# A change to a kernel

A Trainium2 kernel in Tile for eight cores. Each change is traced through the code before it is run; then its result is given, and at the end why.

## The inputs

From the reference program:

~~~python
D_MODEL = 2048
BATCH = 1
SEQ = 512
DEPTH = 2
EXPAND = 2
D_INNER = EXPAND * D_MODEL
CONV_K = 4
EPS = 1e-6
LRU_WIDTH = D_INNER // 2
LRU_BLOCKS = 16
LRU_BLOCK = LRU_WIDTH // LRU_BLOCKS
LRU_C = 8.0
MLSTM_WIDTH = D_INNER - LRU_WIDTH
MLSTM_HEADS = 4
MLSTM_DV = MLSTM_WIDTH // MLSTM_HEADS
MLSTM_DQK = MLSTM_DV // 2
MLSTM_CHUNK = 64
MLSTM_GATE_IN = MLSTM_HEADS * (2 * MLSTM_DQK + MLSTM_DV)
EVEN_IN = LRU_WIDTH + MLSTM_WIDTH + D_INNER
SSD_HEADDIM = 64
SSD_HEADS = D_INNER // SSD_HEADDIM
SSD_GROUPS = 8
SSD_HPG = SSD_HEADS // SSD_GROUPS
SSD_STATE = 128
SSD_CHUNK = 128
SSD_CONV_DIM = D_INNER + 2 * SSD_GROUPS * SSD_STATE
SSD_IN = D_INNER + SSD_CONV_DIM + SSD_HEADS
N_EVEN = (DEPTH + 1) // 2
N_ODD = DEPTH // 2
kernel_name = "hybrid_rglru_mlstm_ssd_trunk"
~~~

The reference program's inputs, by name, type and shape, before any split over the cores:

~~~text
x: bfloat16 [1, 512, 2048]
e_norm: bfloat16 [1, 2048]
e_w_in: bfloat16 [1, 2048, 8192]
e_conv_l_w: bfloat16 [1, 4, 2048]
e_conv_l_b: bfloat16 [1, 2048]
e_lru_wa: bfloat16 [1, 16, 128, 128]
e_lru_ba: bfloat16 [1, 2048]
e_lru_wx: bfloat16 [1, 16, 128, 128]
e_lru_bx: bfloat16 [1, 2048]
e_lru_lam: bfloat16 [1, 2048]
e_conv_m_w: bfloat16 [1, 4, 2048]
e_conv_m_b: bfloat16 [1, 2048]
e_w_q: bfloat16 [1, 4, 512, 256]
e_w_k: bfloat16 [1, 4, 512, 256]
e_w_v: bfloat16 [1, 4, 512, 512]
e_w_o: bfloat16 [1, 4, 512, 512]
e_w_if: bfloat16 [1, 4096, 8]
e_b_if: bfloat16 [1, 8]
e_m_norm: bfloat16 [1, 4, 512]
e_w_out: bfloat16 [1, 4096, 2048]
o_norm: bfloat16 [1, 2048]
o_w_in: bfloat16 [1, 2048, 10304]
o_conv_w: bfloat16 [1, 4, 6144]
o_conv_b: bfloat16 [1, 6144]
o_dt_bias: bfloat16 [1, 64]
o_a_log: bfloat16 [1, 64]
o_d_skip: bfloat16 [1, 64]
o_gnorm: bfloat16 [1, 4096]
o_w_out: bfloat16 [1, 4096, 2048]
final_norm: bfloat16 [2048]
~~~

## The kernel

This version passes the check below. Parts that the changes do not touch are left out, as marked.

~~~python
from contextlib import ExitStack
import concourse.bass as bass
from concourse import mybir
from concourse.masks import make_identity
BF = mybir.dt.bfloat16
F32 = mybir.dt.float32
I32 = mybir.dt.int32
ACT = mybir.ActivationFunctionType
ALU = mybir.AluOpType
GROUP = [list(range(8))]
C8 = ("core_a", "core_b", "hbm")
C4 = ("core_a", "core_b")
EPS = 1e-6
# ... lines 14 to 38 left out
def kernel(tc, ins, outs):
    nc = tc.nc
    out = outs[0]
    V, S, G, PE, SP = nc.vector, nc.scalar, nc.gpsimd, nc.tensor, nc.sync
    H = 256
    with ExitStack() as es:
        con = es.enter_context(tc.sbuf_pool(name="con", bufs=1))
        wp = es.enter_context(tc.sbuf_pool(name="wp", bufs=1))
        st_ = es.enter_context(tc.sbuf_pool(name="state", bufs=1))
        ex = es.enter_context(tc.sbuf_pool(name="exch", bufs=1))
        tmp = es.enter_context(tc.sbuf_pool(name="tmp", bufs=2))
        psa = es.enter_context(tc.psum_pool(name="psa", bufs=3))
        psb = es.enter_context(tc.psum_pool(name="psb", bufs=3))
        psc = es.enter_context(tc.psum_pool(name="psc", bufs=2))
        tags = {"f1": ([128, H], F32, 4), "f2": ([128, 512], F32, 9), "b2": ([128, 512], BF, 9)}
        def T(tag, shape=None, dt=None):
            sh, d, n = tags[tag]
            return tmp.tile(shape or sh, dt or d, name=tag, tag=tag, bufs=n)
# ... lines 57 to 59 left out
        send = [ex.tile([1, H], F32, name=f"send{h}") for h in range(2)]
        recv = [ex.tile([8, H], F32, name=f"recv{h}") for h in range(2)]
        xg = [ex.tile([128, 4096], BF, name=f"xg{h}") for h in range(2)]
        parts = [ex.tile([128, 8, H], BF, name=f"part{i}") for i in range(2)]
        og0 = [ex.tile([128, 2064], BF, name=f"og{i}") for i in range(2)]
        xm_raw = og0[0][:].rearrange("p (m s) -> p m s", m=4)
        yT = og0[1][:, 0:2048].rearrange("p (m s) -> p m s", m=4)
        cc = es.enter_context(tc.collective(replica_groups=GROUP, sems=20,
                                            shared_outs=[t[:] for t in [r1, grecv] + recv + xg + og0]))
        sem_i = [0]
        def bcast(dst, src, acq, block=False, **kw):
            sem = cc.sems[sem_i[0]]
            sem_i[0] += 1
            inc = cc.remote_dma_broadcast_einops(dst, src, remote_sem=sem, **kw)
            cc.wait_inc(sem, inc, acquire=acq, block_collective=block)
        pid = SP.partition_id()
        p256 = SP.snap(pid * 256)
# ... lines 77 to 87 stand in the diff
        V.memset(onesb[:], 1.0)
        onesf = con.tile([128, 256], F32, name="onesf")
        V.memset(onesf[:], 1.0)
        tri = con.tile([128, 128], BF, name="tri")
        G.memset(tri[:], 1.0)
        G.affine_select(out=tri[:], in_=tri[:], pattern=[[1, 128]], compare_op=ALU.is_ge, fill=0.0, base=0,
                        channel_multiplier=-1)
        mneg = con.tile([128, 128], F32, name="mneg")
        G.memset(mneg[:], 0.0)
        G.affine_select(out=mneg[:], in_=mneg[:], pattern=[[1, 128]], compare_op=ALU.is_ge, fill=-1e30, base=0,
                        channel_multiplier=-1)
        mnegb = con.tile([128, 128], BF, name="mnegb")
        V.tensor_copy(mnegb[:], mneg[:])
        mhalf = con.tile([128, 2], F32, name="mhalf")
        V.memset(mhalf[:], -0.5)
        cst = con.tile([128, 4], F32, name="cst")
        V.memset(cst[:, 0:1], EPS)
        V.memset(cst[:, 1:2], LN_HALF)
        V.memset(cst[:, 2:3], 1.0)
        V.memset(cst[:, 3:4], 4 * EPS)
        epsc, lnhc, onec = cst[:, 0:1], cst[:, 1:2], cst[:, 2:3]
        pidx = con.tile([16, 1], I32, name="pidx")
        G.iota(pidx[:], pattern=[[1, 1]], base=0, channel_multiplier=1)
        pod = con.tile([16, 1], I32, name="pod")
        V.tensor_scalar(pod[:], pidx[:], 1, None, ALU.bitwise_and)
        podf = con.tile([16, 1], F32, name="podf")
        V.tensor_copy(podf[:], pod[:])
        self_ = con.tile([16, 128], F32, name="selF")
# ... lines 116 to 121 stand in the diff
        win0 = ins["e_w_in"][0].rearrange("(k p) n -> p k n", p=128)
        hcol = SP.snap((pid // 2) * 512 + 2048)
        hcol2 = SP.snap((pid // 2) * 512 + 2304)
        SP.dma_start(out=wxm[:, 0:8, 0:256], in_=win0[:, 0:8, bass.ds(hcol, 256)])
        SP.dma_start(out=wxm[:, 8:16, 0:256], in_=win0[:, 8:16, bass.ds(hcol, 256)])
        SP.dma_start(out=wxm[:, 0:8, 256:512], in_=win0[:, 0:8, bass.ds(hcol2, 256)])
# ... lines 128 to 154 stand in the diff
        wk = wp.tile([128, 4, 256], BF, name="wk")
        wv = wp.tile([128, 4, 512], BF, name="wv")
        wo = wp.tile([128, 4, 256], BF, name="wo")
        wa = wp.tile([128, 2, 128], BF, name="wa")
        wx = wp.tile([128, 2, 128], BF, name="wx")
        mine128, oth128 = SP.snap(par * 128), SP.snap(128 - par * 128)
        mine256, oth256 = SP.snap(par * 256), SP.snap(256 - par * 256)
        SP.dma_start(out=wa[:], in_=ins["e_lru_wa"][0].rearrange("b i j -> i b j"))
        SP.dma_start(out=wx[:], in_=ins["e_lru_wx"][0].rearrange("b i j -> i b j"))
        vv = ins["e_w_v"][0, 0].rearrange("(k p) n -> p k n", p=128)
        SP.dma_start(out=wv[:, :, 0:256], in_=vv[:, :, bass.ds(mine256, 256)])
        SP.dma_start(out=wv[:, :, 256:512], in_=vv[:, :, bass.ds(oth256, 256)])
        for wt, nm in ((wq, "e_w_q"), (wk, "e_w_k")):
            src = ins[nm][0, 0].rearrange("(k p) n -> p k n", p=128)
            SP.dma_start(out=wt[:, :, 0:128], in_=src[:, :, bass.ds(mine128, 128)])
            SP.dma_start(out=wt[:, :, 128:256], in_=src[:, :, bass.ds(oth128, 128)])
        wif8 = con.tile([128, 4, 8], BF, name="wif8")
        wifsrc = ins["e_w_if"][0]
        SP.dma_start(out=wif8[:, 0, :], in_=wifsrc[bass.ds(p128, 128), :])
        SP.dma_start(out=wif8[:, 1, :], in_=wifsrc[bass.ds(SP.snap(pid * 128 + 1024), 128), :])
        SP.dma_start(out=wif8[:, 2:4, :],
                     in_=wifsrc[bass.ds(SP.snap(pid * 256 + 2048), 256), :].rearrange("(t p) g -> p t g", p=128))
        SP.dma_start(out=wo[:], in_=ins["e_w_o"][0, 0].rearrange("(k p) n -> p k n", p=128))
        for k in range(0, 16, 8):
            SP.dma_start(out=wz0[:, k:k + 8, 0:256], in_=win0[:, k:k + 8, bass.ds(zl, 256)])
            SP.dma_start(out=wz0[:, k:k + 8, 256:512], in_=win0[:, k:k + 8, bass.ds(zm, 256)])
        bif = con.tile([128, 2], BF, name="bif")
        hid = SP.snap(pid // 2)
        bifs = ins["e_b_if"]
        SP.dma_start(out=bif[:, 0:1], in_=bifs[0:1, bass.ds(hid, 1)].to_broadcast([128, 1]))
        SP.dma_start(out=bif[:, 1:2], in_=bifs[0:1, bass.ds(SP.snap(hid + 4), 1)].to_broadcast([128, 1]))
        xown = T("f2", [128, 4, 256], BF)
        SP.dma_start(out=xown[:], in_=ins["x"][0].rearrange("(t p) d -> p t d", p=128)[:, :, bass.ds(p256, 256)])
        wout0 = wp.tile([128, 4, 2048], BF, name="wout0")
        SP.dma_start(out=wout0[:, 0:2, :],
                     in_=ins["e_w_out"][0, bass.ds(p256, 256), :].rearrange("(k p) n -> p k n", p=128))
        SP.dma_start(out=wout0[:, 2:4, :],
                     in_=ins["e_w_out"][0, bass.ds(SP.snap(pid * 256 + 2048), 256), :].rearrange(
                         "(k p) n -> p k n", p=128))
        wxbc = wp.tile([128, 16, 768], BF, name="wB")
        win1 = ins["o_w_in"][0].rearrange("(k p) n -> p k n", p=128)
        scol = (SP.snap(pid * 512 + 4096), SP.snap(pid * 128 + 8192), SP.snap(pid * 128 + 9216))
        for k in range(0, 16, 8):
# ... lines 198 to 212 stand in the diff
            for b in range(blocks):
                PE.transpose(p[:, b, 0:r], rows[0:r, b * 128:(b + 1) * 128], ident[0:r, 0:r])
            V.tensor_copy(dst[:], p[:, :, 0:r])
            return dst
        ve = con.tile([128, 1, 16], F32, name="ve")
# ... lines 218 to 239 stand in the diff
            if rr[0] % 2:
                if scale is None:
                    S.copy(dst, src)
                else:
                    S.activation(dst, src, ACT.Copy, scale=scale)
            else:
                if scale is None:
                    V.tensor_copy(dst, src)
                else:
                    V.tensor_scalar(dst, src, scale, None, ALU.mult)
        def rstd_small(dst, ss, n, eps):
            w = ss.shape[1]
# ... lines 252 to 257 stand in the diff
                ss = tmp.tile([128, 1], F32, name="xss")
                S.activation(og0[1][:, 0:2048], xr_, ACT.Square, accum_out=ss[:])
                r = tmp.tile([128, 1], F32, name="xrs")
                rstd_small(r[:], ss[:], 2048.0, EPS)
                V.tensor_scalar(xr_, xr_, r[:], None, ALU.mult)
            for k4 in range(0, 16, 4):
                p = (psb if h == 0 else psc).tile([128, 4, H], BF, name="b" if h == 0 else "c")
                for k in range(4):
                    for i in range(2):
                        PE.transpose(p[:, k, i * 128:(i + 1) * 128],
                                     xrow[2 * h + i][:, (k4 + k) * 128:(k4 + k + 1) * 128], ident[:])
                for k in range(4):
                    dst = xnT[h][:, k4 + k, :]
                    if k % 2:
                        S.activation(dst, p[:, k, :], ACT.Copy, scale=ve[:, 0, k4 + k:k4 + k + 1])
                    else:
                        V.tensor_scalar(dst, p[:, k, :], ve[:, 0, k4 + k:k4 + k + 1], None, ALU.mult)
        def proj(p, w, c0, h):
            o = p[:, h * H:(h + 1) * H]
            for k in range(16):
                PE.matmul(o, lhsT=w[:, k, c0:c0 + 128], rhs=xnT[h][:, k, :], start=(k == 0), stop=(k == 15))
        def conv(p, raw, o, n, cw, out_last=None):
            S.activation(p[:], raw[:, o:o + n], ACT.Identity, scale=cw[:, 3:4], bias=cw[:, 4:5])
            for d in (1, 2, 3):
                dst = out_last if (d == 3 and out_last is not None) else p[:]
                V.scalar_tensor_tensor(dst, raw[:, o - d:o - d + n], cw[:, 3 - d:4 - d], p[:], ALU.mult, ALU.add)
        def silu2(dst, p):
            n = p.shape[-1]
            t = T("f2" if n > H else "f1")
            S.activation(t[:, 0:n], p, ACT.Tanh, scale=0.5)
            V.scalar_tensor_tensor(dst, t[:, 0:n], 1.0, p, ALU.add, ALU.mult)
        def pa():
# ... lines 290 to 303 stand in the diff
                p2 = pb_()
                PE.matmul(p2[:], lhsT=wx[:, m, :], rhs=xlc[:, m, :], start=True, stop=True)
                tr, ti, a, a2 = T("f2"), T("f2"), T("f2"), T("f2")
                S.activation(tr[:], p[:], ACT.Tanh, scale=0.5, bias=vh[:, m, 0:1])
                S.activation(ti[:], p2[:], ACT.Tanh, scale=0.5, bias=vh[:, m, 1:2])
                S.activation(a[:], tr[:], ACT.Exp, scale=c2[:, m:m + 1], bias=c2[:, m:m + 1])
                S.activation(a2[:], tr[:], ACT.Exp, scale=c4[:, m:m + 1], bias=c4[:, m:m + 1])
                S.activation(tr[:], tr[:], ACT.Tanh, scale=nc2[:, m:m + 1], bias=nc2[:, m:m + 1])
# ... lines 312 to 325 stand in the diff
            for d in range(2):
                V.tensor_copy(wif16[:, :, :, d, :], wif8[:].rearrange("p t (g s) -> p t s g", g=2))
            wvT = T("f2", [128, 2, 512], BF)
            for t in range(2):
                p = psb.tile([128, 512], BF, name="b")
                for k in range(4):
                    PE.transpose(p[:, k * 128:(k + 1) * 128], wv[:, k, t * 128:(t + 1) * 128], ident[:])
                V.tensor_copy(wvT[:, t, :], p[:])
            p = psc.tile([128, 4, 16], F32, name="c")
            for k in range(4):
                for t in range(2):
                    PE.matmul(p[:, k, :], lhsT=wvT[:, t, k * 128:(k + 1) * 128],
                              rhs=wif16[:, 2 + t].rearrange("p s d g -> p (s d g)"), start=(t == 0), stop=(t == 1))
            V.tensor_copy(wvg[:], p[:])
        bifn = con.tile([128, 2], F32, name="bifn")
        V.tensor_copy(bifn[:], bif[:])
        def qk_gates():
            for wt, dst, sc in ((wq, qT, 0.5), (wk, kT, 1.0 / 32.0)):
                for m in range(2):
                    p = pb_()
                    for k in range(4):
                        PE.matmul(p[:], lhsT=wt[:, k, m * 128:(m + 1) * 128], rhs=xmc[:, k, :],
                                  start=(k == 0), stop=(k == 3))
                    S.activation(dst[:, m, :], p[:], ACT.Copy, scale=sc)
            p = psc.tile([16, 512], F32, name="c")
            PE.matmul(p[:], lhsT=wif16[:, 0].rearrange("p s d g -> p (s d g)"), rhs=qT[:, 0, :], start=True, stop=False)
            PE.matmul(p[:], lhsT=wif16[:, 1].rearrange("p s d g -> p (s d g)"), rhs=kT[:, 0, :], start=False, stop=False)
            for k in range(4):
# ... lines 354 to 367 stand in the diff
                    for k in range(4):
                        PE.matmul(p[:, i, :], lhsT=xm_raw[:, k, 4 + st * 128:4 + (st + 1) * 128], rhs=wo[:, k, :],
                                  start=(k == 0), stop=(k == 3))
                t = T("f2", [128, 2, 256], F32)
                S.activation(t[:], p[:], ACT.Tanh, scale=0.5)
                V.tensor_scalar(to1[:, 2 * s2:2 * s2 + 2, :], t[:], 1.0, None, ALU.add)
        nm = st_.tile([128, 512], F32, name="nm")
        nd = st_.tile([128, 4, 128], F32, name="nd")
        def gate_chain():
            pi = psc.tile([128, 512], F32, name="c")
            pf = psc.tile([128, 512], F32, name="c")
            PE.matmul(pf[:], lhsT=self_[:], rhs=grecv[:], start=True, stop=True)
            PE.matmul(pi[:], lhsT=seli[:], rhs=grecv[:], start=True, stop=True)
            e, g, a, mx = T("f2"), T("f2"), T("f2"), T("f2")
# ... lines 382 to 387 stand in the diff
            V.scalar_tensor_tensor(a[:], pi[:], bifn[:, 0:1], g[:], ALU.add, ALU.subtract)
            V.tensor_tensor_scan(mx[:], a[:], a[:], -3e38, ALU.max, ALU.max)
            V.tensor_scalar(nm[:], mx[:], -1.0, None, ALU.mult)
            V.tensor_tensor(nd[:], nm[:].rearrange("p (t j) -> p t j", t=4),
                            mneg[:].unsqueeze(1).to_broadcast([128, 4, 128]), ALU.add)
            V.tensor_tensor(g[0:1, :], g[0:1, :], mx[0:1, :], ALU.add)
            pcol = psc.tile([128, 8], F32, name="c")
            for j, t in enumerate((a, g)):
                for i in range(4):
                    PE.matmul(pcol[:, 4 * j + i:4 * j + i + 1], lhsT=t[0:1, i * 128:(i + 1) * 128],
# ... lines 398 to 404 stand in the diff
                p = pb_()
                for kk in range(2):
                    PE.matmul(p[:, j0:j1], lhsT=kT[:, kk, si * 128:(si + 1) * 128], rhs=qT[:, kk, j0:j1],
                              start=(kk == 0), stop=(kk == 1))
                w = T("f1")
                ac = acol[:, si:si + 1]
                d = j0
                if si >= 2 * h:
                    S.activation(w[:, 0:128], nd[:, si, :], ACT.Exp, bias=ac)
                    d = j0 + 128
# ... lines 415 to 420 stand in the diff
                for si in range(jt + 1):
                    PE.matmul(den[:, i:i + 1], lhsT=P[:, si, jt * 128:(jt + 1) * 128], rhs=onesb[:, 0:1],
                              start=(si == 0), stop=(si == jt))
            r = tmp.tile([128, 2], F32, name="g_r")
            S.activation(r[:], den[:], ACT.Abs)
            V.tensor_tensor(r[:], r[:], emj[:, 2 * h:2 * h + 2], ALU.max)
            V.reciprocal(r[:], r[:])
            ss = tmp.tile([128, 2], F32, name="g_ss")
            nums = []
            for i in range(2):
# ... lines 431 to 433 left out
                for si in range(jt + 1):
                    PE.matmul(num[:], lhsT=P[:, si, jt * 128:(jt + 1) * 128], rhs=vr[:, si, :],
                              start=(si == 0), stop=(si == jt))
                jk = T("b2")
                S.activation(jk[:], num[:], ACT.Square, accum_out=ss[:, i:i + 1])
# ... lines 439 to 445 stand in the diff
                y1 = T("b2", [128, 256], BF)
                V.scalar_tensor_tensor(y1[:], nums[i][:, 0:256], f[:, i:i + 1], to1[:, jt, :], ALU.mult, ALU.mult)
                pt = psc.tile([128, 2, 128], BF, name="c")
                js = slice(jt * 128, (jt + 1) * 128)
                for t in range(2):
                    PE.transpose(pt[:, t, :], y1[:, t * 128:(t + 1) * 128], ident[:])
                for t in range(2):
                    V.scalar_tensor_tensor(yT[:, 2 + t, js], pt[:, t, :], mnw[:, t:t + 1], szT[:, 2 + t, js],
                                           ALU.mult, ALU.mult)
        def own_x():
            for j in range(2):
                p = psc.tile([128, 512], BF, name="c")
                for t in range(4):
                    PE.transpose(p[:, t * 128:(t + 1) * 128], xown[:, t, j * 128:(j + 1) * 128], ident[:])
                copy_any(x0T[:, j, :], p[:])
        part_i = [0]
        def rbuf(l, h, j):
            buf = (xg[1], r1, r1, xg[0])[2 * l + h]
            return buf[:, 2048 * j:2048 * (j + 1)].rearrange("p (r n) -> p r n", r=8)
        def out_proj(h, w, y, l):
            cs = slice(h * H, (h + 1) * H)
            for j in range(2):
                part = parts[part_i[0] % 2]
                part_i[0] += 1
                for s2 in range(4):
                    p = psb.tile([128, 2, H], F32, name="b")
                    for q in range(2):
                        mt = 2 * (2 * s2 + q) + j
                        for k in range(4):
                            PE.matmul(p[:, q, :], lhsT=w[:, k, mt * 128:(mt + 1) * 128], rhs=y[:, k, cs],
                                      start=(k == 0), stop=(k == 3))
                    copy_any(part[:, 2 * s2:2 * s2 + 2, :], p[:])
                dst = rbuf(l, h, j)
                bcast(dst, part[:], [dst], rearrange="R p S n -> S p R n")
        def reduce_piece(l, h, j, res):
            cs = slice(h * H, (h + 1) * H)
            rb_ = rbuf(l, h, j)
            t = T("f2", [128, 4, H], BF)
            V.tensor_tensor(t[:], rb_[:, 0:4, :], rb_[:, 4:8, :], ALU.add)
# ... lines 485 to 519 stand in the diff
            sq = T("b2", [128, 2, H], BF)
            for j in range(2):
                reduce_piece(1, h, j, x1)
                S.activation(sq[:, j, :], x1[:, j, cs], ACT.Square)
                V.tensor_scalar(o[:, j, :], x1[:, j, cs], fnw[:, j:j + 1], None, ALU.mult)
            bufs = og0 if h == 0 else (xg[1], r1)
            for i in range(2):
                t = 2 * h + i
                osend = T("b2", [128, 258], BF)
                p = psc.tile([128, 1], F32, name="c")
                for j in range(2):
                    PE.matmul(p[:], lhsT=sq[:, j, i * 128:(i + 1) * 128], rhs=onesb[:, 0:1], start=(j == 0),
                              stop=(j == 1))
                V.tensor_copy(osend[:, 256:257], p[:])
                V.tensor_tensor(osend[:, 257:258], p[:], osend[:, 256:257], ALU.subtract)
                p = psc.tile([128, 256], BF, name="c")
                for j in range(2):
                    PE.transpose(p[:, j * 128:(j + 1) * 128], o[:, j, i * 128:(i + 1) * 128], ident[:])
                copy_any(osend[:, 0:256], p[:])
                og = bufs[i][:, 0:2064].rearrange("p (r f) -> p r f", r=8)
# ... lines 540 to 546 stand in the diff
                             in_=og[:, :, 0:256])
        xs_raw = st_.tile([128, 6, 516], BF, name="xs_raw", tag="u0")
        xbc = st_.tile([128, 6, 512], BF, name="xbc", tag="u1")
        sz1 = st_.tile([128, 4, 512], BF, name="sz1", tag="xmc")
        y2T = st_.tile([128, 4, 512], BF, name="y2T", tag="szT")
        rowf = con.tile([128, 3, 8], F32, name="rowf")
        V.tensor_copy(rowf[:], row8[:])
        na = con.tile([128, 8], F32, name="na")
        S.activation(na[:], rowf[:, 1, :], ACT.Exp)
        V.tensor_scalar(na[:], na[:], -1.0, None, ALU.mult)
        dskb = row8[:, 2, :]
        vs = [None]
        dts = {}
        def d_dt(h):
            dtb = tmp.tile([128, 2, 8], F32, name="d_dtb")
            p = psc.tile([128, 2, 8], F32, name="c")
            for i in range(2):
                for kt in range(16):
                    l = xg[h][:, kt * H + i * 128:kt * H + (i + 1) * 128]
                    PE.matmul(p[:, i, :], lhsT=l, rhs=wzd[:, kt, 512:520], start=(kt == 0), stop=(kt == 15))
            for i in range(2):
                V.scalar_tensor_tensor(dtb[:, i, :], p[:, i, :], rcs[h][:, i:i + 1], rowf[:, 0, :], ALU.mult, ALU.add)
            e = tmp.tile([128, 2, 8], F32, name="d_e")
            S.activation(e[:], dtb[:], ACT.Abs)
            S.activation(e[:], e[:], ACT.Exp, scale=-1.0)
            S.activation(e[:], e[:], ACT.Ln, bias=onec)
# ... lines 573 to 584 left out
            p = psc.tile([128, 16], F32, name="c")
            PE.matmul(p[:], lhsT=tri[:], rhs=dah[:].rearrange("p a b -> p (a b)"), start=True, stop=False)
            PE.matmul(p[:], lhsT=tri[:], rhs=dal[:].rearrange("p a b -> p (a b)"), start=False, stop=True)
            edl = tmp.tile([128, 2, 8], F32, name="d_edl")
            S.activation(edl[:].rearrange("p a b -> p (a b)"), p[:], ACT.Exp, bias=lnhc)
            dcol = tmp.tile([128, 2, 8], F32, name="d_dcol")
# ... lines 591 to 593 left out
        def d_z(h):
            for i in range(2):
                t = 2 * h + i
                p = pa()
                for kt in range(16):
                    PE.matmul(p[:], lhsT=xg[h][:, kt * H + i * 128:kt * H + (i + 1) * 128], rhs=wzd[:, kt, 0:512],
                              start=(kt == 0), stop=(kt == 15))
                tz = T("f2")
                S.activation(tz[:], p[:], ACT.Tanh, scale=hrs[h][:, i:i + 1])
                V.scalar_tensor_tensor(sz1[:, t, :], tz[:], 1.0, p[:], ALU.add, ALU.mult)
        def d_xbc(h, ms):
            cs = slice(h * H, (h + 1) * H)
            o = 4 + h * H
            for m in ms:
                p = psa.tile([128, H], F32, name="a")
# ... lines 609 to 615 stand in the diff
        sbs = st_.tile([128, 4, 512], BF, name="sbs", tag="P")
        def ssd(h):
            dah, dal, edl, dcol = dts[h]
            for i in range(2):
                c = 2 * h + i
                cl = slice(c * 128, (c + 1) * 128)
                Es = []
                wst = tmp.tile([128, 8], F32, name="s_wst")
                cde = tmp.tile([128, 8], F32, name="s_cde")
                for g in range(2):
                    p = psb.tile([128, 4, 128], F32, name="b")
                    PE.matmul(p[:], lhsT=ident[:], rhs=mnegb[:].unsqueeze(1).to_broadcast([128, 4, 128]),
                              start=True, stop=False)
                    for q in range(4):
                        hd = g * 4 + q
                        PE.matmul(p[:, q, :], lhsT=dah[:, i, hd:hd + 1].to_broadcast([128, 128]), rhs=tri[:],
                                  start=False, stop=False)
                        PE.matmul(p[:, q, :], lhsT=dal[:, i, hd:hd + 1].to_broadcast([128, 128]), rhs=tri[:],
                                  start=False, stop=(q == 3))
                    E = T("b2", [128, 4, 128], BF)
                    for q in range(4):
                        hd = g * 4 + q
                        S.activation(E[:, q, :], p[:, q, :], ACT.Exp, bias=dcol[:, i, hd:hd + 1])
                    S.activation(cde[:, g * 4:g * 4 + 4], p[:, :, 127], ACT.Exp)
                    V.tensor_tensor(wst[:, g * 4:g * 4 + 4], p[:, :, 127], dcol[:, i, g * 4:g * 4 + 4], ALU.add)
# ... lines 641 to 675 left out
                else:
                    V.scalar_tensor_tensor(gf, py[:].rearrange("p a b -> p (a b)"), rcs[h][:, i:i + 1], szc, ALU.mult,
                                           ALU.mult)
                if c < 3:
                    pb = psc.tile([128, 128], BF, name="c")
                    PE.transpose(pb[:], xbc[:, 4, cl], ident[:])
                    Br = T("b2", [128, 128], BF)
                    S.activation(Br[:], pb[:], ACT.Copy, scale=0.5)
                    xw = T("b2", [128, 8, 64], BF)
                    wb = tmp.tile([128, 8], BF, name="s_wb")
                    V.tensor_copy(wb[:], wst[:])
                    G.tensor_tensor(xw[:], xr[:], wb[:].unsqueeze(2).to_broadcast([128, 8, 64]), ALU.mult)
# ... lines 688 to 690 left out
                    sf = st_.tile([128, 8, 64], F32, name="s_sf", tag=("qT", "kT", "qT")[c])
# ... lines 692 to 694 left out
                    else:
                        V.tensor_tensor(sf[:], sst[0][0][:], cde[:].unsqueeze(2).to_broadcast([128, 8, 64]), ALU.mult)
                        V.tensor_tensor(sf[:], sf[:], ps[:], ALU.add)
                    V.tensor_copy(sb, sf[:])
                    sst[0] = (sf, sb)
                ss = tmp.tile([128, 1], F32, name="s_ss")
# ... lines 701 to 707 stand in the diff
                for t in range(4):
                    PE.transpose(pt[:, t, :], gn[:, t * 128:(t + 1) * 128], ident[:])
                V.tensor_tensor(y2T[:, :, cl], pt[:], gnw.unsqueeze(2).to_broadcast([128, 4, 128]), ALU.mult)
        prep(0)
        pm = [pa(), pa(), pa(), pb_()]
# ... lines 713 to 715 left out
        vm = vec(vm_r, 5, 4, "vm")
        vl = vec(vl_r, 8, 2, "vl")
        vn = con.tile([128, 10], F32, name="vn")
        pvn = psc.tile([128, 10], BF, name="c")
        PE.transpose(pvn[:], vn_r[:], ident[0:10, 0:10])
        V.tensor_copy(vn[:], pvn[:])
        mnw, onw, fnw, gnw = vn[:, 0:2], vn[:, 2:4], vn[:, 4:6], vn[:, 6:10]
        vh = con.tile([128, 2, 2], F32, name="vh")
        V.tensor_scalar(vh[:], vl[:, :, 5:7], 0.5, None, ALU.mult)
        lam = vl[:, :, 7]
        c2 = con.tile([128, 2], F32, name="c2")
        nc2 = con.tile([128, 2], F32, name="nc2")
        c4 = con.tile([128, 2], F32, name="c4")
        l0 = tmp.tile([128, 2], F32, name="l0")
        S.activation(l0[:], lam, ACT.Abs)
        S.activation(l0[:], l0[:], ACT.Exp, scale=-1.0)
        S.activation(l0[:], l0[:], ACT.Ln, bias=onec)
        l1 = tmp.tile([128, 2], F32, name="l1")
        V.tensor_scalar(l1[:], lam, -1.0, 0.0, ALU.mult, ALU.max)
        V.tensor_tensor(l1[:], l1[:], l0[:], ALU.add)
# ... lines 736 to 738 left out
        for m in range(4):
            proj(pm[m], wxm, m * 128, 1)
            S.copy(xm_raw[:, m, 4:516], pm[m][:])
            conv(pm[m], xm_raw[:, m, :], 4, 512, vm[:, m, :])
            silu2(xmc[:, m, :], pm[m][:])
        for m in range(2):
            p = pa()
            for h in range(2):
# ... lines 747 to 761 stand in the diff
        V.tensor_scalar(xs_raw[:, :, 0:4], x1[:, 0, 0:24].rearrange("p (a b) -> p a b", a=6), 0.0, None, ALU.mult)
        out_proj(1, wout0, yT, 0)
# ... lines 764 to 769 stand in the diff
        d_xbc(1, (4, 5, 0, 1, 2, 3))
        out_proj(0, wout1, y2T, 1)
        d_z(1)
        ssd(1)
        final(0)
        out_proj(1, wout1, y2T, 1)
        final(1)
~~~

## The check

Each version is built for the chip and then run in the instruction-level simulator with its race detector on. The run must end, and the outputs must be finite and agree with the reference within bounds. A version can fail by a data race, a semaphore race, a deadlock, NaN or inf, wrong values, a read of memory that it has not written, or a refusal by the build. The simulator fills memory that was never written with NaN and refuses most reads of bytes that still belong to an earlier tile. Tile gives a tile its slot at its first write; tiles of one tag take their slots in the order in which the code first writes them, while other ready work may be reordered; a deadlock over slots is found when the kernel is built.

## Change 1, to the kernel above

~~~diff
--- before.py
+++ after.py
@@ -77,11 +77,33 @@
         p128 = SP.snap(pid * 128)
         p512 = SP.snap(pid * 512)
         par = SP.snap(pid % 2)
-        xrow = [xg[t // 2][:, 2048 * (t % 2):2048 * (t % 2) + 2048] for t in range(4)]
+        xnT = [st_.tile([128, 16, H], BF, name=f"u{h}") for h in range(2)]
+        xl_raw = st_.tile([128, 2, 516], BF, name="xl_raw")
+        xmc = st_.tile([128, 4, 512], BF, name="xmc")
+        xlc = st_.tile([128, 2, 512], BF, name="xlc")
+        szT = st_.tile([128, 4, 512], BF, name="szT")
+        qT = st_.tile([128, 2, 512], BF, name="qT")
+        kT = st_.tile([128, 2, 512], BF, name="kT")
+        vr = st_.tile([128, 4, 512], BF, name="vr")
+        x1 = st_.tile([128, 2, 512], F32, name="x1")
+        x0T = st_.tile([128, 2, 512], BF, name="x0T")
+        to1 = st_.tile([128, 4, 256], BF, name="to1")
+        P = st_.tile([128, 4, 512], BF, name="P")
+        xrow = [t[:].rearrange("p a b -> p (a b)") for t in (xmc, szT, vr, P)]
         for i in range(2):
             SP.dma_start(out=xrow[i], in_=ins["x"][0, i * 128:(i + 1) * 128, :])
         ve_r = T("b2", [16, 128], BF)
         S.dma_start(out=ve_r[:], in_=ins["e_norm"][0].rearrange("(k p) -> k p", p=128))
+        vl_r = T("b2", [8, 256], BF)
+        vm_r = T("b2", [5, 512], BF)
+        vn_r = T("b2", [10, 128], BF)
+        S.dma_start(out=vm_r[0:4, :], in_=ins["e_conv_m_w"][0])
+        S.dma_start(out=vm_r[4:5, :], in_=ins["e_conv_m_b"][0:1])
+        S.dma_start(out=vl_r[0:4, :], in_=ins["e_conv_l_w"][0])
+        S.dma_start(out=vl_r[4:5, :], in_=ins["e_conv_l_b"][0:1])
+        S.dma_start(out=vl_r[5:6, :], in_=ins["e_lru_ba"][0:1])
+        S.dma_start(out=vl_r[6:7, :], in_=ins["e_lru_bx"][0:1])
+        S.dma_start(out=vl_r[7:8, :], in_=ins["e_lru_lam"][0:1])
         ident = con.tile([128, 128], BF, name="ident")
         make_identity(nc, ident[:])
         onesb = con.tile([128, 128], BF, name="onesb")
@@ -116,6 +138,14 @@
         V.tensor_scalar(self_[:], onesf[0:16, 0:128], podf[:], None, ALU.mult)
         seli = con.tile([16, 128], F32, name="selI")
         V.tensor_scalar(seli[:], self_[:], -1.0, 1.0, ALU.mult, ALU.add)
+        G.dma_start(out=vn_r[0:2, :], in_=ins["e_m_norm"][0].rearrange("a (k p) -> (a k) p", p=128))
+        G.dma_start(out=vn_r[2:4, :], in_=ins["o_norm"][0].rearrange("(k p) -> k p", p=128))
+        G.dma_start(out=vn_r[4:6, :], in_=ins["final_norm"].rearrange("(k p) -> k p", p=128))
+        G.dma_start(out=vn_r[6:10, :], in_=ins["o_gnorm"][0].rearrange("(k p) -> k p", p=128))
+        row8 = con.tile([128, 3, 8], BF, name="row8")
+        for i, nm in enumerate(("o_dt_bias", "o_a_log", "o_d_skip")):
+            G.dma_start(out=row8[:, i, :], in_=ins[nm][0:1, :].to_broadcast([128, 8]))
+        vs_r = T("f2", [5, 768], BF)
         wxml = wp.tile([128, 16, 768], BF, name="wB")
         wxm, wxl = wxml[:, :, 0:512], wxml[:, :, 512:768]
         wz0 = wp.tile([128, 16, 520], BF, name="wA")
@@ -128,27 +158,8 @@
         SP.dma_start(out=wxm[:, 8:16, 256:512], in_=win0[:, 8:16, bass.ds(hcol2, 256)])
         for i in range(2, 4):
             SP.dma_start(out=xrow[i], in_=ins["x"][0, i * 128:(i + 1) * 128, :])
-        vl_r = T("b2", [8, 256], BF)
-        vm_r = T("b2", [5, 512], BF)
-        vn_r = T("b2", [10, 128], BF)
-        vs_r = T("f2", [5, 768], BF)
-        G.dma_start(out=vm_r[0:4, :], in_=ins["e_conv_m_w"][0])
-        G.dma_start(out=vm_r[4:5, :], in_=ins["e_conv_m_b"][0:1])
         for k in range(0, 16, 8):
             SP.dma_start(out=wxl[:, k:k + 8, :], in_=win0[:, k:k + 8, bass.ds(p256, 256)])
-        SP.dma_start(out=vl_r[0:4, :], in_=ins["e_conv_l_w"][0])
-        SP.dma_start(out=vl_r[4:5, :], in_=ins["e_conv_l_b"][0:1])
-        SP.dma_start(out=vl_r[5:6, :], in_=ins["e_lru_ba"][0:1])
-        SP.dma_start(out=vl_r[6:7, :], in_=ins["e_lru_bx"][0:1])
-        SP.dma_start(out=vl_r[7:8, :], in_=ins["e_lru_lam"][0:1])
-        ccol = (p512, SP.snap(pid * 128 + 4096), SP.snap(pid * 128 + 5120))
-        for (lo, n), c in zip(((0, 512), (512, 128), (640, 128)), ccol):
-            SP.dma_start(out=vs_r[0:4, lo:lo + n], in_=ins["o_conv_w"][0, :, bass.ds(c, n)])
-            SP.dma_start(out=vs_r[4:5, lo:lo + n], in_=ins["o_conv_b"][0:1, bass.ds(c, n)])
-        SP.dma_start(out=vn_r[0:2, :], in_=ins["e_m_norm"][0].rearrange("a (k p) -> (a k) p", p=128))
-        SP.dma_start(out=vn_r[2:4, :], in_=ins["o_norm"][0].rearrange("(k p) -> k p", p=128))
-        SP.dma_start(out=vn_r[4:6, :], in_=ins["final_norm"].rearrange("(k p) -> k p", p=128))
-        SP.dma_start(out=vn_r[6:10, :], in_=ins["o_gnorm"][0].rearrange("(k p) -> k p", p=128))
         zl = SP.snap(pid * 256 + 4096)
         zm = SP.snap(pid * 256 + 6144)
         wq = wp.tile([128, 4, 256], BF, name="wq")
@@ -198,15 +209,15 @@
             SP.dma_start(out=wxbc[:, k:k + 8, 0:512], in_=win1[:, k:k + 8, bass.ds(scol[0], 512)])
         SP.dma_start(out=wxbc[:, :, 512:640], in_=win1[:, :, bass.ds(scol[1], 128)])
         SP.dma_start(out=wxbc[:, :, 640:768], in_=win1[:, :, bass.ds(scol[2], 128)])
+        ccol = (p512, SP.snap(pid * 128 + 4096), SP.snap(pid * 128 + 5120))
+        for (lo, n), c in zip(((0, 512), (512, 128), (640, 128)), ccol):
+            SP.dma_start(out=vs_r[0:4, lo:lo + n], in_=ins["o_conv_w"][0, :, bass.ds(c, n)])
+            SP.dma_start(out=vs_r[4:5, lo:lo + n], in_=ins["o_conv_b"][0:1, bass.ds(c, n)])
         wzd = wp.tile([128, 16, 520], BF, name="wA")
         SP.dma_start(out=wzd[:, :, 512:520], in_=win1[:, :, bass.ds(SP.snap(pid * 8 + 10240), 8)])
         for k in range(0, 16, 8):
             SP.dma_start(out=wzd[:, k:k + 8, 0:512], in_=win1[:, k:k + 8, bass.ds(p512, 512)])
         wout1 = wp.tile([128, 4, 2048], BF, name="wout0")
-        SP.dma_start(out=wout1[:], in_=ins["o_w_out"][0].rearrange("(k p) n -> p k n", p=128))
-        row8 = con.tile([128, 3, 8], BF, name="row8")
-        for i, nm in enumerate(("o_dt_bias", "o_a_log", "o_d_skip")):
-            G.dma_start(out=row8[:, i, :], in_=ins[nm][0:1, :].to_broadcast([128, 8]))
         def vec(rows, r, blocks, name):
             dst = con.tile([128, blocks, r], F32, name=name)
             p = psc.tile([128, blocks, 16], BF, name="c")
@@ -218,22 +229,11 @@
         pve = psc.tile([128, 16], BF, name="c")
         PE.transpose(pve[:], ve_r[:], ident[0:16, 0:16])
         V.tensor_copy(ve[:, 0, :], pve[:])
-        xnT = [st_.tile([128, 16, H], BF, name=f"u{h}") for h in range(2)]
-        xl_raw = st_.tile([128, 2, 516], BF, name="xl_raw")
         V.memset(xm_raw[:, :, 0:4], 0.0)
         V.memset(xl_raw[:, :, 0:4], 0.0)
-        xmc = st_.tile([128, 4, 512], BF, name="xmc")
-        xlc = st_.tile([128, 2, 512], BF, name="xlc")
-        szT = st_.tile([128, 4, 512], BF, name="szT")
-        qT = st_.tile([128, 2, 512], BF, name="qT")
-        kT = st_.tile([128, 2, 512], BF, name="kT")
-        vr = st_.tile([128, 4, 512], BF, name="vr")
-        x1 = st_.tile([128, 2, 512], F32, name="x1")
-        x0T = st_.tile([128, 2, 512], BF, name="x0T")
-        to1 = st_.tile([128, 4, 256], BF, name="to1")
-        P = st_.tile([128, 4, 512], BF, name="P")
         acol = con.tile([128, 4], F32, name="acol")
         emj = con.tile([128, 4], F32, name="emj")
+        pin = tc.keep_in_program_order
         rr = [0]
         def copy_any(dst, src, scale=None):
             rr[0] += 1
@@ -252,6 +252,18 @@
             t = tmp.tile([128, w], F32, name="rsm")
             V.tensor_scalar(t[:], ss, 1.0 / n, eps, ALU.mult, ALU.add)
             G.tensor_tensor(dst, t[:], mhalf[:, 0:w], ALU.pow)
+        def rsqrt_v(dst, ss, n, eps):
+            w = ss.shape[1]
+            v = tmp.tile([128, w], F32, name="nv")
+            t = tmp.tile([128, w], F32, name="nt")
+            y = tmp.tile([128, w], F32, name="ny")
+            V.tensor_scalar(v[:], ss, 1.0 / n, eps, ALU.mult, ALU.add)
+            V.tensor_scalar(t[:].bitcast(I32), v[:].bitcast(I32), 1, None, ALU.logical_shift_right)
+            V.tensor_scalar(y[:].bitcast(I32), t[:].bitcast(I32), -1, 0x5F3759DF, ALU.mult, ALU.add)
+            for it in range(3):
+                V.tensor_tensor(t[:], y[:], y[:], ALU.mult)
+                V.scalar_tensor_tensor(t[:], t[:], -0.5, v[:], ALU.mult, ALU.mult)
+                V.scalar_tensor_tensor(dst if it == 2 else y[:], t[:], 1.5, y[:], ALU.add, ALU.mult)
         def prep(h):
             for i in range(2):
                 xr_ = xrow[2 * h + i]
@@ -290,14 +302,14 @@
             return psa.tile([128, 512], F32, name="a")
         def pb_():
             return psb.tile([128, 512], F32, name="b")
-        def stage_z():
-            for m in range(4):
+        def stage_z(ms):
+            for m in ms:
                 p = pa()
                 for h in range(2):
                     proj(p, wz0, m * 128, h)
                 silu2(szT[:, m, :], p[:])
-        def lru():
-            tl = []
+        tl = []
+        def lru1():
             for m in range(2):
                 p = pb_()
                 PE.matmul(p[:], lhsT=wa[:, m, :], rhs=xlc[:, m, :], start=True, stop=True)
@@ -312,14 +324,19 @@
                 V.scalar_tensor_tensor(a2[:], a2[:], 1.0, tr[:], ALU.add, ALU.mult)
                 V.scalar_tensor_tensor(ti[:], ti[:], 1.0, xlc[:, m, :], ALU.add, ALU.mult)
                 tl.append((tr, ti, a, a2))
+        def lru2():
             for m in range(2):
-                S.activation(tl[m][3][:], tl[m][3][:], ACT.Ln)
+                pin(S.activation(tl[m][3][:], tl[m][3][:], ACT.Ln))
             for m in range(2):
                 tr, ti, a, a2 = tl[m]
-                S.activation(a2[:], a2[:], ACT.Exp, scale=0.5, bias=lnhc)
+                pin(S.activation(a2[:], a2[:], ACT.Exp, scale=0.5, bias=lnhc))
+            for m in range(2):
+                tr, ti, a, a2 = tl[m]
                 V.tensor_tensor(ti[:], ti[:], a2[:], ALU.mult)
                 V.tensor_tensor_scan(tr[:], a[:], ti[:], 0.0, ALU.mult, ALU.add)
-                V.scalar_tensor_tensor(yT[:, m, :], tr[:], 0.5, szT[:, m, :], ALU.mult, ALU.mult)
+        def lru3():
+            for m in range(2):
+                V.scalar_tensor_tensor(yT[:, m, :], tl[m][0][:], 0.5, szT[:, m, :], ALU.mult, ALU.mult)
         wif16 = con.tile([128, 4, 4, 2, 2], BF, name="wif16")
         wvg = con.tile([128, 4, 16], BF, name="wvg")
         def gate_weights():
@@ -354,14 +371,14 @@
                 PE.matmul(p[:], lhsT=wvg[:, k, :], rhs=xm_raw[:, k, 4:516], start=False, stop=(k == 3))
             V.tensor_copy(gsend[:], p[:])
             bcast(grecv[:], gsend[:], [grecv[:]], rearrange="R (S g) f -> S (R g) f")
-        def vo():
-            for st in range(4):
+        def vo(h):
+            for st in (2 * h, 2 * h + 1):
                 p = pb_()
                 for k in range(4):
                     PE.matmul(p[:], lhsT=xm_raw[:, k, 4 + st * 128:4 + (st + 1) * 128], rhs=wv[:, k, :],
                               start=(k == 0), stop=(k == 3))
                 copy_any(vr[:, st, :], p[:])
-            for s2 in range(2):
+            for s2 in (h,):
                 p = psb.tile([128, 2, 256], F32, name="b")
                 for i in range(2):
                     st = 2 * s2 + i
@@ -382,6 +399,7 @@
             S.activation(e[:], pf[:], ACT.Abs, bias=bifn[:, 1:2])
             S.activation(e[:], e[:], ACT.Exp, scale=-1.0)
             S.activation(e[:], e[:], ACT.Ln, bias=onec)
+            lru2()
             V.tensor_scalar(pf[:], pf[:], bifn[:, 1:2], 0.0, ALU.add, ALU.min)
             V.tensor_tensor(e[:], pf[:], e[:], ALU.subtract)
             V.tensor_tensor_scan(g[:], onesf[:, 0:1].to_broadcast([128, 512]), e[:], 0.0, ALU.mult, ALU.add)
@@ -398,7 +416,7 @@
                               rhs=onesf[0:1, 0:1], start=True, stop=True)
             V.tensor_copy(acol[:], pcol[:, 0:4])
             S.activation(emj[:], pcol[:, 4:8], ACT.Exp, scale=-1.0)
-        def mlstm(h):
+        def scores(h):
             for si in range(2 * h + 2):
                 j0 = max(si * 128, h * H)
                 j1 = (h + 1) * H
@@ -415,6 +433,7 @@
                 if d < j1:
                     S.activation(w[:, d - j0:j1 - j0], nm[:, d:j1], ACT.Exp, bias=ac)
                 V.tensor_tensor(P[:, si, j0:j1], p[:, j0:j1], w[:, 0:j1 - j0], ALU.mult)
+        def mlstm(h):
             den = psc.tile([128, 2], F32, name="c")
             for i in range(2):
                 jt = 2 * h + i
@@ -439,7 +458,7 @@
             f = tmp.tile([128, 2], F32, name="g_f")
             V.tensor_tensor(f[:], ss[:], r[:], ALU.mult)
             V.tensor_tensor(f[:], f[:], r[:], ALU.mult)
-            rstd_small(ss[:], f[:], 512.0, EPS)
+            rsqrt_v(ss[:], f[:], 512.0, EPS)
             V.scalar_tensor_tensor(f[:], ss[:], 0.25, r[:], ALU.mult, ALU.mult)
             for i in range(2):
                 jt = 2 * h + i
@@ -485,35 +504,34 @@
             V.tensor_tensor(t[:, 0:2, :], t[:, 0:2, :], t[:, 2:4, :], ALU.add)
             V.tensor_tensor(t[:, 0, :], t[:, 0, :], t[:, 1, :], ALU.add)
             V.tensor_tensor(x1[:, j, cs], t[:, 0, :], res[:, j, cs], ALU.add)
-        rbs = [con.tile([128, H], F32, name=f"rb{h}") for h in range(2)]
-        rcs = [con.tile([128, 2], F32, name=f"rc{h}") for h in range(2)]
+        rbs = [con.tile([128, H + 2], F32, name=f"rb{h}") for h in range(2)]
+        rcs = [rbs[h][:, H:H + 2] for h in range(2)]
         hrs = [con.tile([128, 2], F32, name=f"hr{h}") for h in range(2)]
         def exch0(h):
-            cs = slice(h * H, (h + 1) * H)
-            xgv = xg[h][:].rearrange("p (r j n) -> p r j n", r=8, j=2)
-            sq = T("b2", [128, 2, H], BF)
-            for j in range(2):
-                reduce_piece(0, h, j, x0T)
-                xs = T("b2", [128, H], BF)
-                V.tensor_scalar(xs[:], x1[:, j, cs], onw[:, j:j + 1], None, ALU.mult)
-                bcast(xgv[:, :, j, :], xs[:], [xgv[:, :, j, :]], repeat="R p f -> S p R f")
-                S.activation(sq[:, j, :], x1[:, j, cs], ACT.Square)
-            p = psc.tile([1, H], F32, name="c")
-            for j in range(2):
-                PE.matmul(p[:], lhsT=onesb[:, 0:1], rhs=sq[:, j, :], start=(j == 0), stop=(j == 1))
-            V.tensor_copy(send[h][:], p[:])
-            bcast(recv[h][:], send[h][:], [recv[h][:]], block=(h == 1), repeat="R g f -> S (R g) f")
-            p2 = psc.tile([128, 2], F32, name="c")
-            for i in range(2):
-                PE.matmul(p2[:, i:i + 1], lhsT=recv[h][:, i * 128:(i + 1) * 128], rhs=onesf[0:8, 0:1],
-                          start=True, stop=True)
-            p3 = psc.tile([128, H], F32, name="c")
-            PE.matmul(p3[:], lhsT=onesf[0:8, 0:128], rhs=recv[h][:], start=True, stop=True)
-            rb = rbs[h]
-            S.activation(rb[:], p3[:], ACT.Ln, scale=1.0 / 2048.0, bias=epsc)
-            S.activation(rb[:], rb[:], ACT.Exp, scale=-0.5)
-            rstd_small(rcs[h][:], p2[:], 2048.0, EPS)
-            V.tensor_scalar(hrs[h][:], rcs[h][:], 0.5, None, ALU.mult)
+            with tc.high_priority():
+                cs = slice(h * H, (h + 1) * H)
+                xgv = xg[h][:].rearrange("p (r j n) -> p r j n", r=8, j=2)
+                sq = T("b2", [128, 2, H], BF)
+                for j in range(2):
+                    reduce_piece(0, h, j, x0T)
+                    xs = T("b2", [128, H], BF)
+                    V.tensor_scalar(xs[:], x1[:, j, cs], onw[:, j:j + 1], None, ALU.mult)
+                    bcast(xgv[:, :, j, :], xs[:], [xgv[:, :, j, :]], repeat="R p f -> S p R f")
+                    S.activation(sq[:, j, :], x1[:, j, cs], ACT.Square)
+                p = psc.tile([1, H], F32, name="c")
+                for j in range(2):
+                    PE.matmul(p[:], lhsT=onesb[:, 0:1], rhs=sq[:, j, :], start=(j == 0), stop=(j == 1))
+                V.tensor_copy(send[h][:], p[:])
+                bcast(recv[h][:], send[h][:], [recv[h][:]], block=(h == 1), repeat="R g f -> S (R g) f")
+                p2 = psc.tile([128, H + 2], F32, name="c")
+                PE.matmul(p2[:, 0:H], lhsT=onesf[0:8, 0:128], rhs=recv[h][:], start=True, stop=True)
+                for i in range(2):
+                    PE.matmul(p2[:, H + i:H + i + 1], lhsT=recv[h][:, i * 128:(i + 1) * 128], rhs=onesf[0:8, 0:1],
+                              start=True, stop=True)
+                rb = rbs[h]
+                S.activation(rb[:], p2[:], ACT.Ln, scale=1.0 / 2048.0, bias=epsc)
+                S.activation(rb[:], rb[:], ACT.Exp, scale=-0.5)
+                V.tensor_scalar(hrs[h][:], rcs[h], 0.5, None, ALU.mult)
         def final(h):
             cs = slice(h * H, (h + 1) * H)
             o = T("b2", [128, 2, H], BF)
@@ -540,7 +558,7 @@
                 bcast(og, osend[:], [og], block=(h == 0), repeat="R p f -> S p R f")
                 ss = tmp.tile([128, 2], F32, name="o_ss")
                 V.tensor_reduce(ss[:, 0:1], og[:, :, 256:258], mybir.AxisListType.XY, ALU.add)
-                rstd_small(ss[:, 1:2], ss[:, 0:1], 2048.0, EPS)
+                (rsqrt_v if h == 0 else rstd_small)(ss[:, 1:2], ss[:, 0:1], 2048.0, EPS)
                 V.tensor_scalar(og[:, 0:4, 0:256], og[:, 0:4, 0:256], ss[:, 1:2], None, ALU.mult)
                 S.activation(og[:, 4:8, 0:256], og[:, 4:8, 0:256], ACT.Copy, scale=ss[:, 1:2])
                 SP.dma_start(out=out[0, t * 128:(t + 1) * 128, :].rearrange("s (r f) -> s r f", r=8),
@@ -609,7 +627,7 @@
                 for k in range(16):
                     PE.matmul(p[:], lhsT=wxbc[:, k, m * 128:(m + 1) * 128], rhs=xg[h][:, k * H:(k + 1) * H],
                               start=(k == 0), stop=(k == 15))
-                V.tensor_tensor(xs_raw[:, m, o:o + H], p[:], rbs[h][:], ALU.mult)
+                V.tensor_tensor(xs_raw[:, m, o:o + H], p[:], rbs[h][:, 0:H], ALU.mult)
                 conv(p, xs_raw[:, m, :], o, H, vs[0][:, m, :])
                 silu2(xbc[:, m, cs], p[:])
         sst = [None]
@@ -701,7 +719,7 @@
                 jk = T("b2", [128, 512], BF)
                 S.activation(jk[:], gf, ACT.Square, accum_out=ss[:])
                 rst = tmp.tile([128, 1], F32, name="s_rst")
-                rstd_small(rst[:], ss[:], 512.0, 4 * EPS)
+                rsqrt_v(rst[:], ss[:], 512.0, 4 * EPS)
                 gn = T("b2", [128, 512], BF)
                 V.tensor_scalar(gn[:], gf, rst[:], None, ALU.mult)
                 pt = psc.tile([128, 4, 128], BF, name="c")
@@ -747,15 +765,21 @@
                 proj(p, wxl, m * 128, h)
             S.copy(xl_raw[:, m, 4:516], p[:])
             conv(p, xl_raw[:, m, :], 4, 512, vl[:, m, :], out_last=xlc[:, m, :])
+        gate_weights()
+        lru1()
         vs[0] = vec(vs_r, 5, 6, "vs")
-        gate_weights()
         qk_gates()
         own_x()
-        stage_z()
-        vo()
+        stage_z((0, 2))
         gate_chain()
-        lru()
+        scores(0)
+        scores(1)
+        stage_z((3,))
+        vo(0)
         mlstm(0)
+        stage_z((1,))
+        vo(1)
+        lru3()
         out_proj(0, wout0, yT, 0)
         mlstm(1)
         exch0(0)
@@ -764,6 +788,10 @@
         d_dt(0)
         d_xbc(0, (4, 5, 0, 1, 2, 3))
         exch0(1)
+        wo1 = ins["o_w_out"][0].rearrange("(k p) n -> p k n", p=128)
+        for k in range(4):
+            V.tensor_copy(wout1[:, k, 0:1], rbs[1][:, 0:1])
+            SP.dma_start(out=wout1[:, k, :], in_=wo1[:, k, :])
         d_z(0)
         ssd(0)
         d_dt(1)
~~~

### Trace

1. The diff, in its order.
   - `xrow` moves from `xg` to `xmc, szT, vr, P`; the `st_` tiles are declared earlier.
   - `vm_r`, `vl_r` loads move to the ScalarE queue and `vn_r`, `row8` to GpSimd. `vs_r` (tag `f2`) loads after `wxbc`.
   - The `wout1` load moves behind `exch0(1)`, in four pieces, each preceded by a VectorE copy.
   - `rsqrt_v` is new and used in `mlstm`, `ssd` and `final(0)`.
   - `stage_z` takes a list; `lru` splits in three, with `lru2` inside `gate_chain`; `vo` takes a half; `scores` leaves `mlstm`.
   - `rbs` grows to H+2 columns, `rcs` becomes a slice of it, and `exch0` runs under `tc.high_priority()`.
   - The main sequence is reordered.

2. `xrow`. Each of the four tiles is 4×512 = 2048 bf16 columns, and `rearrange("p a b -> p (a b)")` gives [128, 2048], the width of an x row. Could a row be overwritten before `prep` transposes it? `xmc` is next written by `conv`, `szT` by `silu2` in `stage_z`, `vr` by `vo`, `P` by `scores`. Each is the same tile object, so Tile records the write after the transpose reads. The later tags (`sz1` on `xmc`, `y2T` on `szT`, `sbs` on `P`) take their slots after these releases. `xg` now has no local x data. The first contents of `xg[1]` come from `bcast(dst, part[:], [dst])`: two `j` pieces of 2048 columns fill all 4096 columns of `xg[1]` before `reduce_piece` reads them. Closed.

3. Parameter rows. The `b2` first writes are `ve_r`, `vm_r`, `vl_r`, `vn_r`: four of nine slots. Rows 0–3, 4 fill `vm_r`; 0–3, 4, 5, 6, 7 fill `vl_r`; 0–1, 2–3, 4–5, 6–9 fill `vn_r`. All are plain copies with matching dtypes, which both queue types accept. `row8` is filled before `rowf` copies it.

4. `vs_r` against the `f2` order. The tag's writers run `xown`, `vs_r`, then the `silu2` temporaries. Could `vs_r` stay stuck behind `wxbc`? `wxbc` needs tag `wB`, released only after the `wxl` projections; these need `psa` slots freed by `silu2(xmc[:, m, :], pm[m][:])`, whose `t` comes after `vs_r` in `f2`. That would be a cycle if the load had to follow `wxbc`. It has no data dependence on `wxbc`: it needs DRAM rows and a free `f2` slot, and two of nine slots are in demand then. It is ready work and may be placed ahead of the blocked load. The tag order itself contains no loop.

5. `f2` occupancy in `lru1`. Nine slots. `wvT` in `gate_weights` is gone after its matmuls. Live then: `xown`, `vs_r`, and for m=0 `tr, ti, a, a2`, which is 6; for m=1 `tr, ti, a` make 9. The last `a2` is a tenth tile. Does its release depend on `a2`? `vs_r` is released by `vs[0] = vec(vs_r, 5, 6, "vs")`, which uses PE transposes into tag `c` and one VectorE copy. Tag `c` before it holds only `gate_weights`' `p`, independent of `a2`. In `lru1` both `b` tiles of m=1 are consumed by the `tr` and `ti` activations, which already have slots. So `vec` can proceed, `vs_r` frees, and `a2` gets its slot.

6. `f2` afterwards. Eight `lru` tiles plus `xown` make nine. `qk_gates` needs no `f2`, so `own_x` can run and release `xown`, leaving one slot. `stage_z((0, 2))` uses it twice in succession. `gate_chain` writes `e` (ninth slot), then calls `lru2()` before `g` is written. `lru2` takes no new tile: Ln, Exp, multiply, scan. It releases `ti, a, a2` twice, six slots, keeping the two `tr`. Then `g, a, mx` fit: 2 + 4 = 6. Had `g` been written before `lru2` this would jam; the printed order does not.

7. The order of the remaining reads. `mlstm(0)` reads `P[:, si, ...]` for si 0–1 (from `scores(0)`), `vr` 0–1 and `to1` 0–1 (from `vo(0)`, whose `s2 = 0` writes `to1[:, 0:2, :]`), and `szT` 2 and 3 (from `stage_z((0, 2))` and `((3,))`). `lru3` reads `szT` 0 and 1, the latter from `stage_z((1,))` just before. `out_proj(0)` reads `yT` 0–3, all written. `mlstm(1)` reads `vr` and `to1` 2–3 after `vo(1)`. `scores(1)` fills si 0–2 for columns 256–511 and si 3 for columns 384–511. Each producer precedes its reader.

8. `rsqrt_v`. Could the integer step corrupt the value? VectorE arithmetic is fp32 inside, exact only below 2^24, as the Trainium skill's VectorE page says; the shift is raw-bit and exact. For v near 1.0, bits 0x3F800000 shift to 0x1FC00000; times -1 plus 0x5F3759DF gives about 0x3F7759DF, rounded to some 64 units, about 1e-5 relative. The usual seed error, near 3.4%, dominates. Three Newton passes, `y*(1.5 - 0.5*v*y*y)`, reduce it to about fp32 rounding. `dst` is written only on `it == 2`, after `v` is formed from `ss`, so `final`'s two columns do not clash. v is at least eps, positive.

9. `exch0`. `p2` is [128, 258] fp32, 1032 bytes, within one 2 KiB bank. The three matmuls each have start and stop. A later start clears bits, not data, per the PSUM page of the Trainium skill, and no sum is open, so columns 0:256 stay. The sums over eight `recv` rows reach both forms; Ln with scale 1/2048 and bias eps, then Exp(-0.5), gives the rstd in `rb[:, H:H+2]`. `rcs[h]` is now a slice; the printed uses `rcs[h][:, i:i+1]` still index it. `d_xbc` uses `rbs[h][:, 0:H]`, matching p's 256. The broadcasts keep their traced semaphore indices: 1 + 8 + 6 + 4 = 19 of 20.

10. `wout1`. The copy into `wout1[:, k, 0:1]` is the first write and takes slot `wout0` after both layer-0 `out_proj` calls. The DMA overwrites it as a tracked second write, covering all 2048 columns for k 0–3. The layer-1 `out_proj` comes afterwards. `tc.high_priority()` and `pin` change order, not data dependences; all cores run the same schedule.

11. Space: the new columns add 16 bytes, and the `nv, nt, ny` temporaries are at most two columns wide. Growth is small.

12. The riskiest new access is the tenth `f2` tile, `lru1`'s last `a2`, closed by `vs[0] = vec(vs_r, 5, 6, "vs")`, with `lru2()` ahead of `g` closing the next pinch. No read precedes its writer and no unordered pair was found. The forecast is a pass, with slot deadlock the leftover risk.

Verdict before the run: it passes the check (chance of passing: 73 in 100).

### Result

The version deadlocked.

~~~text
concourse.bass_interp.DeadlockException: Deadlock detected!
Tile a_620 (needed by I-621, InstMatmult from kernel.py::290) is waiting for a slot of tag 'a' (without tag= or offset=, a tile's tag is its name) of pool 'psa' (bufs=3); all of that tag's slots are held by a_359, a_360, a_361.
Tile wB_249 (needed by I-250, InstDMACopy from kernel.py::209) is waiting for a slot of tag 'wB' (without tag= or offset=, a tile's tag is its name) of pool 'wp' (bufs=1); all of that tag's slots are held by wB_208.
If the tiles on a line above must be live at the same time, raise bufs= for their tag or give some of them another tag.
Core 0, ins I-251, InstDMACopy from kernel.py::209 deadlocked waiting for instruction I-250, InstDMACopy from kernel.py::209 to start in instruction I-251
Core 0, ins I-252, InstDMACopy from kernel.py::210 deadlocked waiting for instruction I-251, InstDMACopy from kernel.py::209 to start in instruction I-252
Core 0, ins I-253, InstDMACopy from kernel.py::211 deadlocked waiting for instruction I-252, InstDMACopy from kernel.py::210 to start in instruction I-253
Core 0, ins I-254, InstDMACopy from kernel.py::214 deadlocked waiting for instruction I-253, InstDMACopy from kernel.py::211 to start in instruction I-254
Core 0, ins I-255, InstDMACopy from kernel.py::215 deadlocked waiting for instruction I-254, InstDMACopy from kernel.py::214 to start in instruction I-255
Core 0, ins I-256, InstDMACopy from kernel.py::214 deadlocked waiting for instruction I-255, InstDMACopy from kernel.py::215 to start in instruction I-256
Core 0, ins I-257, InstDMACopy from kernel.py::215 deadlocked waiting for instruction I-256, InstDMACopy from kernel.py::214 to start in instruction I-257
Core 0, ins I-258, InstDMACopy from kernel.py::214 deadlocked waiting for instruction I-257, InstDMACopy from kernel.py::215 to start in instruction I-258
Core 0, ins I-261, InstDMACopy from kernel.py::217 deadlocked waiting for instruction I-259, InstDMACopy from kernels/tile_own_b
~~~

## Trying a fix

The message shows a ring that step 4 describes and then wrongly dismisses. `wB_249`, the `wxbc` of I-250 at line 209, waits for `wB_208`, the `wxml` tile. I-251 to I-253 queue behind it, and I-254 to I-258, the `vs_r` loads at lines 214 and 215, queue behind those: each SP load waits for the earlier one to start, so a ready load does not pass. `vs_r` precedes the `silu2` temporaries in tag `f2`, so they cannot be written. Hence `a_359` to `a_361`, `pm[0]` to `pm[2]`, stay held, `a_620` of the `wxl` projection at line 290 gets no slot, and `wxml` is never released. Moving the load behind `wxbc` set this off. `vs_r` must be issued on SP before the first `wxbc` load; SP stays because `ccol` holds SP registers. No other printed load has this slip.

~~~diff
--- before.py
+++ after.py
@@ -206,12 +206,12 @@
         win1 = ins["o_w_in"][0].rearrange("(k p) n -> p k n", p=128)
         scol = (SP.snap(pid * 512 + 4096), SP.snap(pid * 128 + 8192), SP.snap(pid * 128 + 9216))
+        ccol = (p512, SP.snap(pid * 128 + 4096), SP.snap(pid * 128 + 5120))
+        for (lo, n), c in zip(((0, 512), (512, 128), (640, 128)), ccol):
+            SP.dma_start(out=vs_r[0:4, lo:lo + n], in_=ins["o_conv_w"][0, :, bass.ds(c, n)])
+            SP.dma_start(out=vs_r[4:5, lo:lo + n], in_=ins["o_conv_b"][0:1, bass.ds(c, n)])
         for k in range(0, 16, 8):
             SP.dma_start(out=wxbc[:, k:k + 8, 0:512], in_=win1[:, k:k + 8, bass.ds(scol[0], 512)])
         SP.dma_start(out=wxbc[:, :, 512:640], in_=win1[:, :, bass.ds(scol[1], 128)])
         SP.dma_start(out=wxbc[:, :, 640:768], in_=win1[:, :, bass.ds(scol[2], 128)])
-        ccol = (p512, SP.snap(pid * 128 + 4096), SP.snap(pid * 128 + 5120))
-        for (lo, n), c in zip(((0, 512), (512, 128), (640, 128)), ccol):
-            SP.dma_start(out=vs_r[0:4, lo:lo + n], in_=ins["o_conv_w"][0, :, bass.ds(c, n)])
-            SP.dma_start(out=vs_r[4:5, lo:lo + n], in_=ins["o_conv_b"][0:1, bass.ds(c, n)])
         wzd = wp.tile([128, 16, 520], BF, name="wA")
         SP.dma_start(out=wzd[:, :, 512:520], in_=win1[:, :, bass.ds(SP.snap(pid * 8 + 10240), 8)])
~~~

No load ahead of `vs_r` now waits for a slot that needs `vs_r`, so `silu2` can free tag `a`, the `wxl` projections run and `wxbc` gets `wB`. The `f2` order stays `xown`, `vs_r`, and no space is added. The leftover risk is what the first stop hid: the tenth `f2` tile in `lru1` needs `vec(vs_r, ...)` to be placed ahead of it, and the late `wout1` loads and new numerics have not run. A pass is likely. Chance of passing: 82 in 100.

The patched version passed the check.

The pass confirms that loading `vs_r` ahead of `wxbc` ends the deadlock, and that `lru1`'s tenth `f2` tile and the late `wout1` loads stop nothing; the patched version was not run on a chip. The `ccol` loop makes six `vs_r` loads, so "I-254 to I-258" leaves out the last, likely `I-259`. The patch cures the fault for the check and gives up only the late `vs_r` load. No other printed place needs mending.

## Why change 1 failed

The deciding rule joins two orders. First writes of one tag keep code order, which is the check's rule; here the loads issued from `SP` at lines 209 to 217 keep their order too, which the message shows. The `f2` link is not in the message but follows from the code, and the passing run, which moved only these loads, bears it out. Before the change the `vs_r` loads stood well ahead of `wxbc`, which protected the same `silu2` lines.

On a chip. The build stops while the instructions are being ordered, so no program exists and nothing reaches a chip.

The trace in hindsight. Step 4 went wrong. It drew the whole cycle, then dropped it with "It is ready work and may be placed ahead of the blocked load." Lack of a data dependence on `wxbc` was taken as freedom to overtake on the same issuing engine, which by the message these loads did not have. The step should have followed the cycle to the failure instead of closing on an unproved reordering.

Step 12 named the tenth `f2` tile as the riskiest place, but the block comes earlier, at the `pm` `silu2` temporaries. The patched version passed with that tenth tile unchanged, so the finding of step 5 holds.

Step 8 overstates a rounding: 64 units near 0.97 are about 4e-6, not 1e-5, without effect on its finding. The count of 19 broadcasts in step 9 is right. Step 1 errs on `row8`: its loads were already issued from GpSimd and only moved earlier. Step 2 names the wrong writer of `xmc`: `conv(pm[m], ...)` writes `pm[m]`, and `silu2(xmc[:, m, :], pm[m][:])` writes `xmc`, without effect on its finding. Step 6's "Had `g` been written before `lru2` this would jam" is not shown: `lru2` takes no new tile and does not read `g`, so its work could still run and free slots, as step 5 lets `vec` do.

To carry over. When a change moves a load behind another load on the same issuing engine, and the loads there may be held in order as these were, add that order to the tag order of first writes, and check whether the load in front waits for a slot that only work behind the moved load's tile can free.
